# A change to a kernel

A Trainium2 kernel in Tile for eight cores. Each change is traced through the code before it is run; then its result is given, and at the end why.

## The reference

~~~python
import jax
import jax.numpy as jnp
from jax import lax
import numpy as np
D_MODEL = 1024
BATCH = 1
SEQ = 512
DEPTH = 1
CHUNK = 64
Q_BLOCK = 128
EPS = 1e-6
H_M = 4
W_M = D_MODEL // 2
DH_M = W_M // H_M
CONV_K = 4
H_F = 8
W_F = D_MODEL // 2
DH_F = W_F // H_F
D_FF = (8 * D_MODEL + 3 * 256 - 1) // (3 * 256) * 256
IN_SIZES = (W_M, W_M, W_M, W_M, H_M, H_M, W_F, W_F, W_F, H_F, D_MODEL, D_MODEL)
N_IN = sum(IN_SIZES)
MF_OFF = 4 * W_M + H_M
FF_OFF = 4 * W_M + 2 * H_M + 3 * W_F
kernel_name = "hybrid_mlstm_fox_block"
def rmsnorm(x, g):
    xf = x.astype(jnp.float32)
    y = xf * lax.rsqrt(jnp.mean(xf * xf, axis=-1, keepdims=True) + EPS)
    return (y * g.astype(jnp.float32)).astype(x.dtype)
def split_heads(t, n_heads):
    b, s, _ = t.shape
    return t.reshape(b, s, n_heads, -1).transpose(0, 2, 1, 3)
def merge_heads(t):
    b, h, s, d = t.shape
    return t.transpose(0, 2, 1, 3).reshape(b, s, h * d)
def causal_depthwise_conv(u, w, b):
    y = lax.conv_general_dilated(
        u, w[:, None, :].astype(u.dtype), window_strides=(1,),
        padding=[(CONV_K - 1, 0)], dimension_numbers=("NWC", "WIO", "NWC"),
        feature_group_count=u.shape[-1])
    return y + b.astype(u.dtype)
def mlstm_chunkwise(q, k, v, log_i, log_f):
    bsz, nh, s, d = q.shape
    nc = s // CHUNK
    def to_chunks(t):
        t = t.reshape(bsz, nh, nc, CHUNK, *t.shape[3:])
        return jnp.moveaxis(t, 2, 0)
    causal = jnp.tril(jnp.ones((CHUNK, CHUNK), dtype=bool))
    def step(carry, inp):
        c_mat, n_vec, m_prev = carry
        qc, kc, vc, ic, fc = inp
        b = jnp.cumsum(fc, axis=-1)
        log_d = jnp.where(causal, b[..., :, None] - b[..., None, :] + ic[..., None, :], -jnp.inf)
        m_inter = b + m_prev[..., None]
        m_t = jnp.maximum(m_inter, jnp.max(log_d, axis=-1))
        a = jnp.exp(m_inter - m_t)
        s_qk = jnp.einsum("bhtd,bhsd->bhts", qc, kc) * jnp.exp(log_d - m_t[..., None])
        num = a[..., None] * jnp.einsum("bhtk,bhkv->bhtv", qc, c_mat) + jnp.einsum("bhts,bhsv->bhtv", s_qk, vc)
        den = a * jnp.einsum("bhtk,bhk->bht", qc, n_vec) + jnp.sum(s_qk, axis=-1)
        h = num / jnp.maximum(jnp.abs(den), jnp.exp(-m_t))[..., None]
        b_last = b[..., -1]
        log_w = b_last[..., None] - b + ic
        m_new = jnp.maximum(b_last + m_prev, jnp.max(log_w, axis=-1))
        decay = jnp.exp(b_last + m_prev - m_new)
        w = jnp.exp(log_w - m_new[..., None])
        c_new = decay[..., None, None] * c_mat + jnp.einsum("bhs,bhsk,bhsv->bhkv", w, kc, vc)
        n_new = decay[..., None] * n_vec + jnp.einsum("bhs,bhsk->bhk", w, kc)
        return (c_new, n_new, m_new), h
    init = (jnp.zeros((bsz, nh, d, d), jnp.float32),
            jnp.zeros((bsz, nh, d), jnp.float32),
            jnp.zeros((bsz, nh), jnp.float32))
    _, hs = lax.scan(step, init, (to_chunks(q), to_chunks(k), to_chunks(v),
                                  to_chunks(log_i), to_chunks(log_f)))
    return jnp.moveaxis(hs, 0, 2).reshape(bsz, nh, s, d)
def forgetting_attention(q, k, v, log_f):
    s = q.shape[2]
    scale = q.shape[-1] ** -0.5
    cum = jnp.cumsum(log_f, axis=-1)
    outs = []
    for blk in range(s // Q_BLOCK):
        lo = blk * Q_BLOCK
        hi = lo + Q_BLOCK
        logits = (jnp.einsum("bhtd,bhsd->bhts", q[:, :, lo:hi], k[:, :, :hi]) * scale
                  + (cum[:, :, lo:hi, None] - cum[:, :, None, :hi]))
        mask = (lo + jnp.arange(Q_BLOCK))[:, None] >= jnp.arange(hi)[None, :]
        p = jax.nn.softmax(jnp.where(mask, logits, -jnp.inf), axis=-1)
        outs.append(jnp.einsum("bhts,bhsd->bhtd", p, v[:, :, :hi]))
    return jnp.concatenate(outs, axis=2)
def swiglu(h, w_gate, w_up, w_down):
    return (jax.nn.silu(h @ w_gate) * (h @ w_up)) @ w_down
def setup_float32(seed: int = 0) -> dict:
    key = jax.random.key(0)
    ks = jax.random.split(key, 16)
    def dense(k, shape, fan_in):
        return jax.random.normal(k, shape, jnp.float32) * fan_in ** -0.5
    def gain(k, shape):
        return 1.0 + 0.02 * jax.random.normal(k, shape, jnp.float32)
    x = jax.random.normal(ks[0], (BATCH, SEQ, D_MODEL), jnp.float32)
    norm1_g = gain(ks[1], (DEPTH, D_MODEL))
    w_in = dense(ks[2], (DEPTH, D_MODEL, N_IN), D_MODEL)
    b_in = 0.02 * jax.random.normal(ks[3], (DEPTH, N_IN), jnp.float32)
    b_in = b_in.at[:, MF_OFF:MF_OFF + H_M].add(jnp.linspace(3.0, 6.0, H_M))
    b_in = b_in.at[:, FF_OFF:FF_OFF + H_F].add(jnp.linspace(2.0, 6.0, H_F))
    conv_w = dense(ks[4], (DEPTH, CONV_K, 2 * W_M), CONV_K)
    conv_b = 0.02 * jax.random.normal(ks[5], (DEPTH, 2 * W_M), jnp.float32)
    mlstm_norm_g = gain(ks[6], (DEPTH, W_M))
    w_br_mlstm = dense(ks[7], (DEPTH, W_M, D_MODEL), W_M)
    w_br_fox = dense(ks[8], (DEPTH, W_F, D_MODEL), W_F)
    w_out = dense(ks[9], (DEPTH, D_MODEL, D_MODEL), D_MODEL)
    norm2_g = gain(ks[10], (DEPTH, D_MODEL))
    w_gate = dense(ks[11], (DEPTH, D_MODEL, D_FF), D_MODEL)
    w_up = dense(ks[12], (DEPTH, D_MODEL, D_FF), D_MODEL)
    w_down = dense(ks[13], (DEPTH, D_FF, D_MODEL), D_FF)
    norm_f_g = gain(ks[14], (D_MODEL,))
    return {"x": x, "norm1_g": norm1_g, "w_in": w_in, "b_in": b_in,
            "conv_w": conv_w, "conv_b": conv_b, "mlstm_norm_g": mlstm_norm_g,
            "w_br_mlstm": w_br_mlstm, "w_br_fox": w_br_fox, "w_out": w_out,
            "norm2_g": norm2_g, "w_gate": w_gate, "w_up": w_up, "w_down": w_down,
            "norm_f_g": norm_f_g}
def reference_float32(x, norm1_g, w_in, b_in, conv_w, conv_b, mlstm_norm_g, w_br_mlstm,
              w_br_fox, w_out, norm2_g, w_gate, w_up, w_down, norm_f_g):
    f32 = jnp.float32
    split_points = np.cumsum(IN_SIZES)[:-1].tolist()
    for l in range(DEPTH):
        h = rmsnorm(x, norm1_g[l])
        z = h @ w_in[l] + b_in[l]
        mq, mk, mv, mo, mi, mf, fq, fk, fv, ff, gm, gf = jnp.split(z, split_points, axis=-1)
        qk = jax.nn.silu(causal_depthwise_conv(jnp.concatenate([mq, mk], axis=-1), conv_w[l], conv_b[l]))
        mq, mk = qk[..., :W_M], qk[..., W_M:]
        hm = mlstm_chunkwise(
            split_heads(mq, H_M).astype(f32),
            split_heads(mk, H_M).astype(f32) * DH_M ** -0.5,
            split_heads(mv, H_M).astype(f32),
            mi.astype(f32).transpose(0, 2, 1),
            jax.nn.log_sigmoid(mf.astype(f32)).transpose(0, 2, 1))
        hm = hm * lax.rsqrt(jnp.mean(hm * hm, axis=-1, keepdims=True) + EPS)
        y_m = (merge_heads(hm) * mlstm_norm_g[l].astype(f32)
               * jax.nn.sigmoid(mo.astype(f32))).astype(x.dtype)
        hf = forgetting_attention(
            split_heads(fq, H_F).astype(f32),
            split_heads(fk, H_F).astype(f32),
            split_heads(fv, H_F).astype(f32),
            jax.nn.log_sigmoid(ff.astype(f32)).transpose(0, 2, 1))
        y_f = merge_heads(hf).astype(x.dtype)
        mix = jax.nn.sigmoid(gm) * (y_m @ w_br_mlstm[l]) + jax.nn.sigmoid(gf) * (y_f @ w_br_fox[l])
        x = x + mix @ w_out[l]
        x = x + swiglu(rmsnorm(x, norm2_g[l]), w_gate[l], w_up[l], w_down[l])
    return rmsnorm(x, norm_f_g)
_drawn_inputs = setup_float32
def setup_float32(seed=0):
    import zlib
    import numpy as np
    out = dict(_drawn_inputs(seed))
    spreads = {}
    factors = {'norm1_g': 4.34,
     'conv_b': 52.859,
     'mlstm_norm_g': 8.0,
     'norm2_g': 4.102,
     'norm_f_g': 8.235}
    for name, (base, spread) in spreads.items():
        noise = np.random.default_rng([zlib.crc32(name.encode()), seed]).standard_normal(out[name].shape)
        drawn = base * np.exp(spread * noise) if base else spread * noise
        out[name] = jnp.asarray(drawn.astype(out[name].dtype))
    for name, factor in factors.items():
        out[name] = (out[name] * factor).astype(out[name].dtype)
    return out
def setup_inputs():
    return {k: jnp.asarray(v).astype(jnp.bfloat16) for k, v in setup_float32(0).items()}
def reference(**inputs):
    out = reference_float32(**{k: v.astype(jnp.float32) for k, v in inputs.items()})
    return jax.tree.map(lambda v: v.astype(jnp.bfloat16), out)
~~~

## The kernel

This version passes the check below. Parts that the changes do not touch are left out, as marked.

~~~python
from contextlib import ExitStack
from concourse import mybir
import concourse.bass as bass
A = mybir.ActivationFunctionType
OP = mybir.AluOpType
AX = mybir.AxisListType
BF = mybir.dt.bfloat16
F32 = mybir.dt.float32
EPS = 1e-6
NEG = -1e30
def input_shard_spec():
    return {
        "w_gate": (None, None, ("core_a", "core_b", "hbm")),
        "w_up": (None, None, ("core_a", "core_b", "hbm")),
        "w_down": (None, ("core_a", "core_b", "hbm"), None),
    }
def kernel(tc, ins, outs):
    nc = tc.nc
    out = outs[0]
    x = ins["x"]
    V, S, P, T = nc.vector, nc.scalar, nc.gpsimd, nc.tensor
    ds = bass.ds
    with tc.sbuf_pool(name="sb", bufs=1) as pool, tc.psum_pool(name="ps", bufs=6) as pp, ExitStack() as stack, \
            tc.manual_schedule(engines={mybir.EngineType.PE, mybir.EngineType.Activation, mybir.EngineType.DVE, mybir.EngineType.Pool}):
        def sb(shape, dt, name):
            return pool.tile(shape, dt, name=name)
        def bank(name, dt=F32, tag="b"):
            return pp.tile([128, 512 if dt == F32 else 1024], dt, name=name, tag=tag, bufs=6 if tag == "b" else 1)
        NLE, SILU, EXPS = "natural_log_exp_and_others", "silu_and_others", "exp_and_others"
# ... lines 30 to 56 left out
        nrm2 = sb([8, 128], BF, "nrm2")
# ... lines 58 to 63 left out
        xres = sb([64, 1024], BF, "xres")
# ... lines 65 to 74 left out
        wga = sb([128, 8, 352], BF, "wga")
        wup = sb([128, 8, 352], BF, "wup")
# ... lines 77 to 87 left out
        wz = sb([128, 512], BF, "wz")
        V.memset(wz[:], 0.0)
        dum = bank("dum", tag="d")
        def warm(n):
            for _ in range(n):
                T.matmul(dum[:], lhsT=wz[:, 0:128], rhs=wz[:], start=True, stop=True)
        ident = sb([128, 128], BF, "ident")
        P.affine_select(ident[:], wz[:, 0:128], pattern=[[-1, 128]], compare_op=OP.not_equal, fill=1.0, base=0, channel_multiplier=1)
        epsc = sb([128, 1], F32, "epsc")
        V.memset(epsc[:], EPS)
        onesf = sb([128, 1], F32, "onesf")
        V.memset(onesf[:], 1.0)
        ones = sb([128, 512], BF, "ones")
        V.memset(ones[:], 1.0)
        onesb = ones[0:1, 0:128]
# ... lines 103 to 106 left out
        qa = sb([128, 512], BF, "qa")
        ka = sb([128, 512], BF, "ka")
# ... lines 109 to 111 left out
        P.memset(ka[96:100, :], 1.0)
        maskN = sb([128, 128], BF, "maskN")
        P.affine_select(maskN[:], wz[:, 0:128], pattern=[[-1, 128]], compare_op=OP.is_ge, fill=NEG, base=0, channel_multiplier=1)
        maskT = sb([128, 128], BF, "maskT")
        P.affine_select(maskT[:], wz[:, 0:128], pattern=[[1, 128]], compare_op=OP.is_ge, fill=NEG, base=0, channel_multiplier=-1)
        zrow = sb([1, 512], F32, "zrow")
        P.memset(zrow[:], 0.0)
        vf = sb([128, 4, 65], BF, "vf")
        vm = sb([128, 4, 129], BF, "vm")
# ... lines 121 to 125 left out
        gtr = [sb([128, 8, 64], BF, "gtf"), sb([128, 8, 64], BF, "gtm")]
        h2a = [sb([128, 2, 8, 64], BF, f"h2a{p_}") for p_ in range(4)]
        rsa = sb([128, 8, 64], F32, "rsa")
# ... lines 129 to 135 left out
        nsem = [0]
        def exchange(dst, src, **kw):
            s_ = sem[nsem[0]]
            nsem[0] += 1
            inc = cc.remote_dma_broadcast_einops(dst, src, remote_sem=s_, **kw)
            cc.wait_inc(s_, inc, acquire=[dst])
        def exchange_y(n, src):
            tp = bank(f"yp{n}", BF)
            for i in range(4):
                T.transpose(tp[0:64, i * 128:(i + 1) * 128], src[:, i, :], ident[:])
            V.tensor_copy(yT[n][:], tp[0:64, 0:512])
            exchange(yr[n][:], yT[n][:], rearrange="R (j a) (S t) -> S (R a) j t", sizes=dict(a=16, t=64))
# ... lines 148 to 150 left out
        for nme, off, n in (("mi", pidp // 2 + 2048, 1), ("mf", pidp // 2 + 2052, 1), ("ff", pidp + 3592, 1),
                            ("fq", pidp * 64 + 2056, 64), ("fk", pidp * 64 + 2568, 64),
                            ("mq", (pidp // 2) * 128, 128), ("mk", (pidp // 2) * 128 + 512, 128),
                            ("fv", pidp * 64 + 3080, 64), ("mv", (pidp // 2) * 128 + 1024, 128), ("mo", pidp * 64 + 1536, 64),
                            ("gm", pidp * 128 + 3600, 128), ("gf", pidp * 128 + 4624, 128)):
            if nme == "fv":
                cv = sb([4, 2, 128], BF, "cv")
                cbr = sb([1, 2, 128], BF, "cbr")
                for qk in range(2):
                    P.tensor_copy(cv[:, qk, :], cvw[:, ds((pidp // 2) * 128 + 512 * qk, 128)])
                    P.tensor_copy(cbr[:, qk, :], cvb[:, ds((pidp // 2) * 128 + 512 * qk, 128)])
            P.tensor_copy(brow[0:1, o:o + n], ball[0:1, ds(off, n)])
            seg[nme] = o
            o += n
        misc = bank("misc", tag="g")
        warm(3)
        T.matmul(misc[:, 0:8], lhsT=nrm[:], rhs=ident[0:8, 0:8], start=True, stop=True)
        g1 = sb([128, 8], F32, "g1")
# ... lines 169 to 172 left out
        gpv = misc[:, 16:28].rearrange("p (b c) -> p b c", c=3)
        def gate_cols(i):
            for k in range(8):
                T.matmul(gpv[:, i, :], lhsT=hT[:, k, i * 128:(i + 1) * 128], rhs=wg3[:, k, :], start=(k == 0), stop=(k == 7))
        zf = bank("zf")
        def zf_part(h):
            for k in range(8):
                T.matmul(zf[:, h * 256:(h + 1) * 256], lhsT=wfqk[:, k, :], rhs=hT[:, k, h * 256:(h + 1) * 256], start=(h == 0 and k == 0), stop=False)
# ... lines 181 to 194 left out
        rs = sb([128, 4], F32, "rs")
# ... lines 196 to 213 left out
        rbp = bank("rbp")
        def rs_rows():
            for i in range(4):
                for h_, part_ in enumerate((rsh, rsl)):
                    T.matmul(rbp[:, i * 128:(i + 1) * 128], lhsT=part_[:, i:i + 1].broadcast_to([128, 128]), rhs=ident[:], start=(h_ == 0), stop=(h_ == 1))
        def bias_cols():
            for qk in range(2):
                T.matmul(misc[:, 40 + 4 * qk:44 + 4 * qk], lhsT=cv[:, qk, :], rhs=ident[0:4, 0:4], start=True, stop=True)
                T.matmul(misc[:, 52 + qk:53 + qk], lhsT=cbr[0:1, qk, :], rhs=onesb[0:1, 0:1], start=True, stop=True)
            for j, nme in enumerate(("mq", "mk", "gf", "gm")):
                T.matmul(misc[:, 48 + j:49 + j], lhsT=brow[0:1, seg[nme]:seg[nme] + 128], rhs=onesb[0:1, 0:1], start=True, stop=True)
# ... lines 225 to 243 left out
        V.tensor_sub(lsp[:, 1, :], lsf, lsp[:, 0, :])
        def proj(dst, w, nme=None, mid=None):
            for k in range(8):
                T.matmul(dst[:], lhsT=w[:, k, :], rhs=hT[:, k, :], start=(k == 0), stop=(k == 7 and nme is None))
                if mid and k in mid:
                    mid[k]()
            if nme:
                T.matmul(dst[:], lhsT=brow[0:1, seg[nme]:seg[nme] + 128], rhs=ivr[0:1, :], start=False, stop=True)
        cp = misc[:, 32:40]
        def cumsum():
            for h_ in range(2):
                T.matmul(cp[:, 0:8], lhsT=tri[:], rhs=lsp[:, h_, :], start=(h_ == 0), stop=False)
            for h_ in range(2):
                for c in (2, 4, 6):
                    T.matmul(cp[:, c:8], lhsT=ones[:, 0:128], rhs=lsp[:, h_, 0:8 - c], start=False, stop=(h_ == 1 and c == 6))
# ... lines 259 to 264 left out
        rows = bank("rows")
        def splits():
            for i in range(4):
                T.matmul(splp[64:67, i * 128:(i + 1) * 128], lhsT=spl[:, i, :], rhs=ident[:], start=True, stop=True)
            for i in range(4):
                T.matmul(rows[0:1, i * 128:(i + 1) * 128], lhsT=spn[:, i:i + 1], rhs=ident[:], start=True, stop=True)
        def zq(k0, k1):
            for k in range(k0, k1):
                T.matmul(zp0[:], lhsT=wmq[:, k, :], rhs=hT[:, k, :], start=(k == 0), stop=(k == 7))
# ... lines 274 to 284 left out
        V.scalar_tensor_tensor(rem[:], cum[:, :, 1], -1.0, spl[:, :, 0], OP.mult, OP.subtract)
        V.tensor_copy(spl[:, :, 1], rem[:])
        V.tensor_sub(spl[:, :, 2], rem[:], spl[:, :, 1])
        zq(2, 7)
        splits()
        zq(7, 8)
        bias_cols()
        V.scalar_tensor_tensor(qa[0:64, :], zf[0:64, :], 0.125, rsb[0:64, :], OP.mult, OP.mult)
        V.tensor_tensor(ka[0:64, :], zf[64:128, :], rsb[64:128, :], OP.mult)
        cols = sb([128, 14], F32, "cols")
        S.activation(cols[:], misc[:, 40:54], A.Copy)
        diag = sb([128, 8, 128], BF, "diag")
        sw = sb([128, 2, 3], F32, "sw")
        cb = sb([128, 2], F32, "cb")
        gb2 = sb([128, 2], F32, "gb2")
        tv = cols[:, 0:8].rearrange("p (q j) -> p q j", q=2)
        for j in range(4):
            P.tensor_scalar(diag[:, j, :], ident[:], cols[:, j:j + 1], None, OP.mult)
        P.tensor_tensor(sw[:, :, 0:2], tv[:, :, 0:2], tv[:, :, 2:4], OP.add)
# ... lines 304 to 312 left out
        nM = sb([1, 512], BF, "nM")
        V.tensor_tensor_scan(nM[:], zrow[:], rows[0:1, :], 0.0, OP.min, OP.min)
        V.tensor_tensor(uq[:, 0, 3:515], zp0[:], rsb[:], OP.mult)
        u = sb([128, 4], F32, "u")
        V.tensor_scalar(u[:], nu[:], -1.0, None, OP.mult)
        zp1 = bank("zp1")
        s1 = [bank("s1a"), bank("s1b"), bank("s1c")]
        reg = {3: (0, 0), 2: (1, 0), 0: (1, 384), 1: (2, 0)}
        nm = sb([128, 4], BF, "nm")
        def scores():
            for i in (3, 1, 2, 0):
                b, c = reg[i]
                n = 128 * (i + 1)
                T.matmul(s1[b][:, c:c + n], lhsT=qa[0:67, i * 128:(i + 1) * 128], rhs=ka[0:67, 0:n], start=True, stop=False)
                T.matmul(s1[b][:, c + n - 128:c + n], lhsT=ident[:], rhs=maskN[:], start=False, stop=True)
# ... lines 328 to 332 left out
        qkT = sb([128, 2, 512], BF, "qkT")
# ... lines 334 to 336 left out
                T.matmul(cvp[:], lhsT=diag[:, 4 * qk + j, :], rhs=uq[:, qk, j:j + 512], start=(j == 0), stop=(j == 3))
            S.activation(qkT[:, qk, :], cvp[:], A.Silu, bias=cb[:, qk:qk + 1])
        S.preload_act_table_set(EXPS)
        bdm = sb([128, 4, 128], BF, "bdm")
        P.affine_select(bdm[:], wz[:].rearrange("p (b t) -> p b t", b=4), pattern=[[-1, 4], [0, 128]], compare_op=OP.not_equal, fill=1.0, base=-96, channel_multiplier=1)
        pair = sb([128, 128], F32, "pair")
        P.memset(pair[:], 0.0)
        for d in range(-96, 97, 32):
            P.affine_select(pair[:], pair[:], pattern=[[-1, 128]], compare_op=OP.not_equal, fill=1.0, base=d, channel_multiplier=1)
        selu = sb([128, 2, 32], BF, "selu")
        P.memset(selu[:], 0.0)
        for r in range(8):
            P.affine_select(selu[:], selu[:], pattern=[[1, 2], [-1, 32]], compare_op=OP.not_equal, fill=1.0, base=-32 * r, channel_multiplier=2)
        tho = sb([128, 4, 64], BF, "tho")
        rsh5 = sb([128, 4], F32, "rsh5")
        P.tensor_scalar(rsh5[:], rs[:], 0.5, None, OP.mult)
        def vproj(b):
            vp = bank(f"vp{b}")
            vpv = vp[:].rearrange("p (b c) -> p b c", b=2)
            for i in range(2):
                for k in range(8):
                    T.matmul(vpv[:, i, :], lhsT=hT[:, k, (2 * b + i) * 128:(2 * b + i + 1) * 128], rhs=wvo[:, k, :], start=(k == 0), stop=False)
                T.matmul(vpv[:, i, :], lhsT=ivr[0:1, (2 * b + i) * 128:(2 * b + i + 1) * 128], rhs=brow[0:1, seg["fv"]:seg["fv"] + 256], start=False, stop=True)
            return vpv
        def vevac(b, vpv):
            rb = rs[:, 2 * b:2 * b + 2].unsqueeze(2)
            V.tensor_tensor(vf[:, 2 * b:2 * b + 2, 0:64], vpv[:, :, 0:64], rb.broadcast_to([128, 2, 64]), OP.mult)
            V.tensor_tensor(vm[:, 2 * b:2 * b + 2, 0:128], vpv[:, :, 64:192], rb.broadcast_to([128, 2, 128]), OP.mult)
            for i in range(2):
                S.activation(tho[:, 2 * b + i, :], vpv[:, i, 192:256], A.Tanh, scale=rsh5[:, 2 * b + i:2 * b + i + 1])
        mcp = misc[:, 54:58]
        for i in range(4):
            T.matmul(mcp[:, i:i + 1], lhsT=nM[0:1, i * 128:(i + 1) * 128], rhs=onesb[0:1, 0:1], start=True, stop=True)
        vp0 = vproj(0)
        nmp = misc[96:100, 64:192]
        T.matmul(nmp, lhsT=nm[:], rhs=ident[:], start=True, stop=True)
        V.tensor_tensor(qa[96:100, :].rearrange("p (b t) -> p b t", b=4), nmp.unsqueeze(1).broadcast_to([4, 4, 128]), bdm[96:100], OP.mult)
        reg2 = {0: (0, 0), 1: (1, 0), 3: (1, 384), 2: (2, 0)}
        es = sb([128, 3, 512], BF, "es")
        ebs = [bank("e0"), bank("e1"), bank("e2")]
        for bb, js in ((0, (0,)), (1, (1, 3)), (2, (2,))):
            for j in js:
                c = reg2[j][1]
                n = 512 - 128 * j
                T.matmul(ebs[bb][:, c:c + n], lhsT=onesb, rhs=nM[0:1, j * 128:512], start=True, stop=False)
                T.matmul(ebs[bb][:, c:c + 128], lhsT=ident[:], rhs=maskT[:], start=False, stop=True)
            for j in js:
                c = reg2[j][1]
                n = 512 - 128 * j
                S.activation(es[:, bb, c:c + n], ebs[bb][:, c:c + n], A.Exp, bias=u[:, j:j + 1])
        em = sb([128, 4], F32, "em")
        V.tensor_tensor(em[:], mcp, cum[:, :, 0], OP.subtract)
        V.tensor_scalar(em[:], em[:], 40.0, None, OP.min)
        S.activation(em[:], em[:], A.Exp)
        s2 = [bank("s2a"), bank("s2b"), bank("s2c")]
        pt = sb([128, 3, 512], BF, "pt")
        for j in (0, 1, 3, 2):
            bb, c = reg2[j]
            n = 512 - 128 * j
            T.matmul(s2[bb][:, c:c + n], lhsT=ka[0:100, j * 128:(j + 1) * 128], rhs=qa[0:100, j * 128:512], start=True, stop=False)
            T.matmul(s2[bb][:, c:c + 128], lhsT=ident[:], rhs=maskT[:], start=False, stop=True)
        vevac(0, vp0)
        S.activation(pt[:, 0, :], s2[0][:], A.Exp)
        S.activation(pt[:, 1, :], s2[1][:], A.Exp)
        S.activation(pt[:, 2, 0:256], s2[2][:, 0:256], A.Exp)
        wt = sb([128, 3, 512], BF, "wt")
        sms = [bank("sm0"), bank("sm1"), bank("sm2")]
        for bb, js in ((0, (0,)), (1, (1, 3)), (2, (2,))):
            for j in js:
                c = reg2[j][1]
                n = 512 - 128 * j
                T.matmul(sms[bb][:, c:c + n], lhsT=qkT[:, 1, j * 128:(j + 1) * 128], rhs=qkT[:, 0, j * 128:512], start=True, stop=True)
            n = 512 if bb < 2 else 256
            V.scalar_tensor_tensor(wt[:, bb, 0:n], sms[bb][:, 0:n], 128.0 ** -0.5, es[:, bb, 0:n], OP.mult, OP.mult)
        vp1 = vproj(1)
        vevac(1, vp1)
        mgh = sb([128, 64], F32, "mgh")
# ... lines 414 to 417 left out
        gT = sb([128, 2, 512], BF, "gT")
        gtmp = [sb([128, 512], BF, f"gtmp{g}") for g in range(2)]
        gq = [bank("gq0", tag="g"), None]
        def gates(g, k0, k1):
            for k in range(k0, k1):
                T.matmul(gq[g][:], lhsT=wgg[:, k, 128 - 128 * g:256 - 128 * g], rhs=hT[:, k, :], start=(k == 0), stop=(k == 7))
        def half(h):
            return slice(0, 512) if h is None else slice(256 * h, 256 * h + 256)
        def gmul(g, h=None):
            V.tensor_tensor(gtmp[g][:, half(h)], gq[g][:, half(h)], rsb[:, half(h)], OP.mult)
        def gtanh(g, h=None):
            S.activation(gT[:, g, half(h)], gtmp[g][:, half(h)], A.Tanh, scale=0.5, bias=gb2[:, g:g + 1])
        gates(0, 0, 3)
        fo = bank("fo")
        fov = fo[:, 0:260].rearrange("p (b c) -> p b c", c=65)
        for i in range(4):
            for j in range(i + 1):
                b, c = reg2[j]
                cc_ = c + (i - j) * 128
                T.matmul(fov[:, i, :], lhsT=pt[:, b, cc_:cc_ + 128], rhs=vf[:, j, :], start=(j == 0), stop=(j == i))
        fr = sb([128, 4, 1], F32, "fr")
        V.reciprocal(fr[:], fov[:, :, 64:65])
        yf = sb([128, 4, 64], BF, "yf")
        V.tensor_tensor(yf[:], fov[:, :, 0:64], fr[:].broadcast_to([128, 4, 64]), OP.mult)
        mo = [bank("mo0"), bank("mo1")]
        mov = [t[:, 0:258].rearrange("p (b c) -> p b c", c=129) for t in mo]
        dm = sb([128, 4], F32, "dm")
        ssn = sb([128, 4], F32, "ssn")
        for i in range(4):
            for j in range(i + 1):
                b, c = reg2[j]
                cc_ = c + (i - j) * 128
                T.matmul(mov[i // 2][:, i % 2, :], lhsT=wt[:, b, cc_:cc_ + 128], rhs=vm[:, j, :], start=(j == 0), stop=(j == i))
        for b in range(2):
            S.activation(dm[:, 2 * b:2 * b + 2], mov[b][:, :, 128], A.Abs)
            for i in range(2 * b, 2 * b + 2):
# ... lines 454 to 460 left out
        P.tensor_tensor(st[:], st[:], mhalf[:], OP.pow)
        gmul(0)
        gtanh(0)
        xrT = sb([128, 8, 64], BF, "xrT")
        xtp = bank("xtp", BF)
        for k in range(8):
            T.transpose(xtp[:, k * 64:(k + 1) * 64], xres[:, k * 128:(k + 1) * 128], ident[0:64, 0:64])
        S.activation(xrT[:].rearrange("p k t -> p (k t)"), xtp[:, 0:512], A.Copy)
        g2p = bank("g2p")
        T.matmul(g2p[:, 0:8], lhsT=nrm2[:], rhs=ident[0:8, 0:8], start=True, stop=True)
        g2 = sb([128, 8], F32, "g2")
        V.tensor_copy(g2[:], g2p[:, 0:8])
        ym = sb([128, 4, 64], BF, "ym")
        for i in range(4):
            V.scalar_tensor_tensor(ym[:, i, :], mov[i // 2][:, i % 2, ds((pidv % 2) * 64, 64)], st[:, i:i + 1], go[:, i, :], OP.mult, OP.mult)
        gq[1] = bank("gq1")
        gates(1, 0, 8)
        exchange_y(1, ym)
        exchange(gtr[0][:], gT[:, 0, :], rearrange="R c (S t) -> S c R t", sizes=dict(t=64))
        for h in range(2):
            gmul(1, h)
        for h in range(2):
            gtanh(1, h)
        exchange(gtr[1][:], gT[:, 1, :], rearrange="R c (S t) -> S c R t", sizes=dict(t=64))
        S.preload_act_table_set(NLE)
        for k in range(8):
            S.activation(wga[:, k, :], wga[:, k, :], A.Copy, scale=g2[:, k:k + 1])
        wbr = [wbf, wbm]
        ops_ = [bank("op0"), bank("op1")]
        opv = [t[:, 0:256].rearrange("p (k t) -> p k t", k=4) for t in ops_]
        pm = [sb([128, 8, 64], F32 if g == 0 else BF, f"pm{g}") for g in range(2)]
        for g in range(2):
            bp = bank(f"bp{g}")
            bpv = bp[:].rearrange("p (k t) -> p k t", k=8)
            for k in range(8):
                for j in range(4):
                    T.matmul(bpv[:, k, :], lhsT=wbr[g][:, j, k * 128:(k + 1) * 128], rhs=yr[g][:, j, :], start=(j == 0), stop=(j == 3))
            for hf in range(2):
                kk = slice(4 * hf, 4 * hf + 4)
                V.scalar_tensor_tensor(pm[g][:, kk, :], gtr[g][:, kk, :], 1.0, bpv[:, kk, :], OP.add, OP.mult)
                if g == 1:
                    V.tensor_tensor(pm[1][:, kk, :], pm[1][:, kk, :], pm[0][:, kk, :], OP.add)
        for k in range(6):
            V.tensor_scalar(wup[:, k, :], wup[:, k, :], g2[:, k:k + 1], None, OP.mult)
        for hf in range(2):
            for n in range(8):
                for k in range(4 * hf, 4 * hf + 4):
                    T.matmul(opv[n // 4][:, n % 4, :], lhsT=wo[:, k, n * 128:(n + 1) * 128], rhs=pm[1][:, k, :], start=(k == 0 and n % 4 == 0), stop=(k == 7 and n % 4 == 3))
        x2h = sb([128, 8, 64], BF, "x2h")
        for p_ in range(4):
            kk = slice(2 * p_, 2 * p_ + 2)
            V.scalar_tensor_tensor(x2h[:, kk, :], opv[p_ // 2][:, 2 * (p_ % 2):2 * (p_ % 2) + 2], 0.5, xrT[:, kk, :], OP.mult, OP.add)
            exchange(h2a[p_][:], x2h[:, kk, :], repeat="R p k t -> S p k R t")
        for k in range(6, 8):
            V.tensor_scalar(wup[:, k, :], wup[:, k, :], g2[:, k:k + 1], None, OP.mult)
        x2f = sb([128, 512], F32, "x2f")
        x2l = sb([128, 8, 64], BF, "x2l")
        x2fv = x2f[:].rearrange("p (k t) -> p k t", k=8)
        for p_ in range(2):
            kk = slice(4 * p_, 4 * p_ + 4)
            V.scalar_tensor_tensor(x2fv[:, kk, :], opv[p_], 0.5, xrT[:, kk, :], OP.mult, OP.add)
        sq2 = sb([128, 8, 64], BF, "sq2")
        S.activation(sq2[:].rearrange("p k t -> p (k t)"), x2f[:], A.Square)
        warm(3)
        small = bank("small")
        for k in range(8):
            T.matmul(small[:, 0:64], lhsT=ones[:, 0:128], rhs=sq2[:, k, :], start=(k == 0), stop=(k == 7))
        v2 = sb([128, 64], F32, "v2")
        rs2 = sb([128, 64], F32, "rs2")
        S.activation(v2[:], small[:, 0:64], A.Ln, bias=epsc[:], scale=1.0 / 1024)
        S.activation(rs2[:], v2[:], A.Exp, scale=-0.5)
        S.preload_act_table_set(SILU)
        V.tensor_tensor(x2l[:].rearrange("p k t -> p (k t)"), x2f[:], x2h[:].rearrange("p k t -> p (k t)"), OP.subtract)
        exchange(rsa[:], rs2[:], repeat="R p t -> S p R t")
        rsaf = rsa[:].rearrange("p r t -> p (r t)")
        accs = [bank("acc0", tag="g"), bank("acc1", tag="d")]
        for s_, part_ in enumerate((x2h, x2l)):
            for h in range(2):
                for q in range(2):
                    for c in range(4):
                        T.matmul(accs[h][32 * c:32 * c + 32, q * 128:q * 128 + 128], lhsT=part_[:, 2 * c + q, :].rearrange("p (u h) -> p h u", h=2)[:, h], rhs=ident[:], start=(s_ == 0 and q == 0), stop=False)
        hh = [sb([128, 512], BF, f"hh{b}") for b in range(3)]
        gs = [sb([128, 512], F32, f"gs{b}") for b in range(3)]
        gub = [(bank(f"gb{b}"), bank(f"ub{b}")) for b in range(3)]
        sl = [sb([128, 512], BF, f"sl{b}") for b in range(3)]
        nb = (128, 128, 96)
        for p_ in range(4):
            for gu in range(2):
                for b in range(3):
                    n = nb[b]
                    t, w = gub[b][gu], (wga, wup)[gu]
                    for kk in range(2):
                        k = 2 * p_ + kk
                        T.matmul(t[0:n, :], lhsT=w[:, k, b * 128:b * 128 + n], rhs=h2a[p_][:, kk].rearrange("p r t -> p (r t)"), start=(p_ == 0 and kk == 0), stop=(p_ == 3 and kk == 1))
                    if p_ == 3 and gu == 0:
                        V.tensor_tensor(gs[b][0:n, :], t[0:n, :], rsaf[0:n, :], OP.mult)
                        S.activation(sl[b][0:n, :], gs[b][0:n, :], A.Silu)
                    elif p_ == 3:
                        V.tensor_tensor(hh[b][0:n, :], t[0:n, :], sl[b][0:n, :], OP.mult)
        S.preload_act_table_set(NLE)
        small = bank("rc")
        for i in range(4):
            T.matmul(small[:, i:i + 1], lhsT=rsaf[0:1, :].rearrange("p (m i) -> p i m", i=4)[:, i], rhs=onesf[0:1, 0:1], start=True, stop=True)
        r4 = sb([128, 4], F32, "r4")
        V.tensor_copy(r4[:], small[:, 0:4])
        pieces = [(i, c, c + 512, c == 0) for i in (0, 2, 1) for c in (0, 512)]
        pieces += [(3, 0, 512, True), (3, 512, 768, False), (3, 768, 1024, True)]
        dps = {}
        def down(e, bs):
            i, c0, c1, _ = e
            if e not in dps:
                dps[e] = bank(f"dp{i}{c0}")
            for b in bs:
                n = nb[b]
                lh = hh[b][0:n, :].rearrange("p (m i) -> p i m", i=4)[:, i]
                T.matmul(dps[e][:, 0:c1 - c0], lhsT=lh, rhs=wdn[0:n, b, c0:c1], start=(b == 0), stop=(b == 2))
# ... lines 577 to 608 left out
~~~

## The check

Each version is built for the chip and then run in the instruction-level simulator with its race detector on. The run must end, and the outputs must be finite and agree with the reference within bounds. A version can fail by a data race, a semaphore race, a deadlock, NaN or inf, wrong values, a read of memory that it has not written, or a refusal by the build. The simulator fills memory that was never written with NaN and refuses most reads of bytes that still belong to an earlier tile. Tile gives a tile its slot at its first write; tiles of one tag take their slots in the order in which the code first writes them, while other ready work may be reordered; a deadlock over slots is found when the kernel is built. The race detector takes semaphore waits and drains, with what follows from them, as order. Queue order serves between TensorE's matmuls and transposes, except in the row-tile case below; on another engine it does not order a compute instruction's write after an earlier compute instruction's read, whatever the distance. It also counts as data races, when nothing orders them, two engines on one PSUM bank and 32-partition quadrant, reads included; two matmuls from different row tiles of one tiling mode into one bank and quadrant; and two Pool instructions in which different Q7 cores both read or both write the same 16 partitions, the cores being counted from each operand's start partition. A wait on an engine's compute instruction covers its earlier compute instructions. Most reads of SBUF or PSUM bytes last written under another tensor's name are refused, padding included.

## Change 1, to the kernel above

~~~diff
--- before.py
+++ after.py
@@ -112,8 +112,6 @@
         P.memset(ka[96:100, :], 1.0)
         maskN = sb([128, 128], BF, "maskN")
         P.affine_select(maskN[:], wz[:, 0:128], pattern=[[-1, 128]], compare_op=OP.is_ge, fill=NEG, base=0, channel_multiplier=1)
-        maskT = sb([128, 128], BF, "maskT")
-        P.affine_select(maskT[:], wz[:, 0:128], pattern=[[1, 128]], compare_op=OP.is_ge, fill=NEG, base=0, channel_multiplier=-1)
         zrow = sb([1, 512], F32, "zrow")
         P.memset(zrow[:], 0.0)
         vf = sb([128, 4, 65], BF, "vf")
@@ -154,6 +152,12 @@
                             ("fv", pidp * 64 + 3080, 64), ("mv", (pidp // 2) * 128 + 1024, 128), ("mo", pidp * 64 + 1536, 64),
                             ("gm", pidp * 128 + 3600, 128), ("gf", pidp * 128 + 4624, 128)):
             if nme == "fv":
+                bdm = sb([128, 4, 128], BF, "bdm")
+                P.affine_select(bdm[:], wz[:].rearrange("p (b t) -> p b t", b=4), pattern=[[-1, 4], [0, 128]], compare_op=OP.not_equal, fill=1.0, base=-96, channel_multiplier=1)
+                pair = sb([128, 128], F32, "pair")
+                P.memset(pair[:], 0.0)
+                for d in range(-96, 97, 32):
+                    P.affine_select(pair[:], pair[:], pattern=[[-1, 128]], compare_op=OP.not_equal, fill=1.0, base=d, channel_multiplier=1)
                 cv = sb([4, 2, 128], BF, "cv")
                 cbr = sb([1, 2, 128], BF, "cbr")
                 for qk in range(2):
@@ -162,6 +166,10 @@
             P.tensor_copy(brow[0:1, o:o + n], ball[0:1, ds(off, n)])
             seg[nme] = o
             o += n
+        selu = sb([128, 2, 32], BF, "selu")
+        P.memset(selu[:], 0.0)
+        for r in range(8):
+            P.affine_select(selu[:], selu[:], pattern=[[1, 2], [-1, 32]], compare_op=OP.not_equal, fill=1.0, base=-32 * r, channel_multiplier=2)
         misc = bank("misc", tag="g")
         warm(3)
         T.matmul(misc[:, 0:8], lhsT=nrm[:], rhs=ident[0:8, 0:8], start=True, stop=True)
@@ -285,10 +293,11 @@
         V.scalar_tensor_tensor(rem[:], cum[:, :, 1], -1.0, spl[:, :, 0], OP.mult, OP.subtract)
         V.tensor_copy(spl[:, :, 1], rem[:])
         V.tensor_sub(spl[:, :, 2], rem[:], spl[:, :, 1])
-        zq(2, 7)
+        zq(2, 3)
+        bias_cols()
+        zq(3, 7)
         splits()
         zq(7, 8)
-        bias_cols()
         V.scalar_tensor_tensor(qa[0:64, :], zf[0:64, :], 0.125, rsb[0:64, :], OP.mult, OP.mult)
         V.tensor_tensor(ka[0:64, :], zf[64:128, :], rsb[64:128, :], OP.mult)
         cols = sb([128, 14], F32, "cols")
@@ -297,6 +306,8 @@
         sw = sb([128, 2, 3], F32, "sw")
         cb = sb([128, 2], F32, "cb")
         gb2 = sb([128, 2], F32, "gb2")
+        rsh5 = sb([128, 4], F32, "rsh5")
+        P.tensor_scalar(rsh5[:], rs[:], 0.5, None, OP.mult)
         tv = cols[:, 0:8].rearrange("p (q j) -> p q j", q=2)
         for j in range(4):
             P.tensor_scalar(diag[:, j, :], ident[:], cols[:, j:j + 1], None, OP.mult)
@@ -337,26 +348,16 @@
                 T.matmul(cvp[:], lhsT=diag[:, 4 * qk + j, :], rhs=uq[:, qk, j:j + 512], start=(j == 0), stop=(j == 3))
             S.activation(qkT[:, qk, :], cvp[:], A.Silu, bias=cb[:, qk:qk + 1])
         S.preload_act_table_set(EXPS)
-        bdm = sb([128, 4, 128], BF, "bdm")
-        P.affine_select(bdm[:], wz[:].rearrange("p (b t) -> p b t", b=4), pattern=[[-1, 4], [0, 128]], compare_op=OP.not_equal, fill=1.0, base=-96, channel_multiplier=1)
-        pair = sb([128, 128], F32, "pair")
-        P.memset(pair[:], 0.0)
-        for d in range(-96, 97, 32):
-            P.affine_select(pair[:], pair[:], pattern=[[-1, 128]], compare_op=OP.not_equal, fill=1.0, base=d, channel_multiplier=1)
-        selu = sb([128, 2, 32], BF, "selu")
-        P.memset(selu[:], 0.0)
-        for r in range(8):
-            P.affine_select(selu[:], selu[:], pattern=[[1, 2], [-1, 32]], compare_op=OP.not_equal, fill=1.0, base=-32 * r, channel_multiplier=2)
         tho = sb([128, 4, 64], BF, "tho")
-        rsh5 = sb([128, 4], F32, "rsh5")
-        P.tensor_scalar(rsh5[:], rs[:], 0.5, None, OP.mult)
-        def vproj(b):
+        def vproj(b, mid=None):
             vp = bank(f"vp{b}")
             vpv = vp[:].rearrange("p (b c) -> p b c", b=2)
             for i in range(2):
                 for k in range(8):
                     T.matmul(vpv[:, i, :], lhsT=hT[:, k, (2 * b + i) * 128:(2 * b + i + 1) * 128], rhs=wvo[:, k, :], start=(k == 0), stop=False)
                 T.matmul(vpv[:, i, :], lhsT=ivr[0:1, (2 * b + i) * 128:(2 * b + i + 1) * 128], rhs=brow[0:1, seg["fv"]:seg["fv"] + 256], start=False, stop=True)
+                if i == 0 and mid:
+                    mid()
             return vpv
         def vevac(b, vpv):
             rb = rs[:, 2 * b:2 * b + 2].unsqueeze(2)
@@ -367,38 +368,39 @@
         mcp = misc[:, 54:58]
         for i in range(4):
             T.matmul(mcp[:, i:i + 1], lhsT=nM[0:1, i * 128:(i + 1) * 128], rhs=onesb[0:1, 0:1], start=True, stop=True)
-        vp0 = vproj(0)
+        T.matmul(misc[:, 58:66], lhsT=nrm2[:], rhs=ident[0:8, 0:8], start=True, stop=True)
+        eb = bank("eb")
+        T.matmul(eb[:], lhsT=onesb, rhs=nM[0:1, :], start=True, stop=True)
         nmp = misc[96:100, 64:192]
-        T.matmul(nmp, lhsT=nm[:], rhs=ident[:], start=True, stop=True)
+        vp0 = vproj(0, lambda: T.matmul(nmp, lhsT=nm[:], rhs=ident[:], start=True, stop=True))
         V.tensor_tensor(qa[96:100, :].rearrange("p (b t) -> p b t", b=4), nmp.unsqueeze(1).broadcast_to([4, 4, 128]), bdm[96:100], OP.mult)
+        g2 = sb([128, 8], F32, "g2")
+        V.tensor_copy(g2[:], misc[:, 58:66])
         reg2 = {0: (0, 0), 1: (1, 0), 3: (1, 384), 2: (2, 0)}
         es = sb([128, 3, 512], BF, "es")
-        ebs = [bank("e0"), bank("e1"), bank("e2")]
-        for bb, js in ((0, (0,)), (1, (1, 3)), (2, (2,))):
-            for j in js:
-                c = reg2[j][1]
-                n = 512 - 128 * j
-                T.matmul(ebs[bb][:, c:c + n], lhsT=onesb, rhs=nM[0:1, j * 128:512], start=True, stop=False)
-                T.matmul(ebs[bb][:, c:c + 128], lhsT=ident[:], rhs=maskT[:], start=False, stop=True)
-            for j in js:
-                c = reg2[j][1]
-                n = 512 - 128 * j
-                S.activation(es[:, bb, c:c + n], ebs[bb][:, c:c + n], A.Exp, bias=u[:, j:j + 1])
+        def causal(t, j):
+            b, c = reg2[j]
+            P.affine_select(t[:, b, c:c + 128], t[:, b, c:c + 128], pattern=[[1, 128]], compare_op=OP.is_ge, fill=0.0, base=0, channel_multiplier=-1)
+        for j in (0, 1, 3, 2):
+            b, c = reg2[j]
+            S.activation(es[:, b, c:c + 512 - 128 * j], eb[:, j * 128:512], A.Exp, bias=u[:, j:j + 1])
+            causal(es, j)
         em = sb([128, 4], F32, "em")
         V.tensor_tensor(em[:], mcp, cum[:, :, 0], OP.subtract)
         V.tensor_scalar(em[:], em[:], 40.0, None, OP.min)
-        S.activation(em[:], em[:], A.Exp)
         s2 = [bank("s2a"), bank("s2b"), bank("s2c")]
         pt = sb([128, 3, 512], BF, "pt")
         for j in (0, 1, 3, 2):
             bb, c = reg2[j]
             n = 512 - 128 * j
-            T.matmul(s2[bb][:, c:c + n], lhsT=ka[0:100, j * 128:(j + 1) * 128], rhs=qa[0:100, j * 128:512], start=True, stop=False)
-            T.matmul(s2[bb][:, c:c + 128], lhsT=ident[:], rhs=maskT[:], start=False, stop=True)
+            T.matmul(s2[bb][:, c:c + n], lhsT=ka[0:100, j * 128:(j + 1) * 128], rhs=qa[0:100, j * 128:512], start=True, stop=True)
         vevac(0, vp0)
-        S.activation(pt[:, 0, :], s2[0][:], A.Exp)
-        S.activation(pt[:, 1, :], s2[1][:], A.Exp)
-        S.activation(pt[:, 2, 0:256], s2[2][:, 0:256], A.Exp)
+        for bb, js in ((0, (0,)), (1, (1, 3)), (2, (2,))):
+            n = 512 if bb < 2 else 256
+            S.activation(pt[:, bb, 0:n], s2[bb][:, 0:n], A.Exp)
+            for j in js:
+                causal(pt, j)
+        S.activation(em[:], em[:], A.Exp)
         wt = sb([128, 3, 512], BF, "wt")
         sms = [bank("sm0"), bank("sm1"), bank("sm2")]
         for bb, js in ((0, (0,)), (1, (1, 3)), (2, (2,))):
@@ -461,30 +463,18 @@
         P.tensor_tensor(st[:], st[:], mhalf[:], OP.pow)
         gmul(0)
         gtanh(0)
-        xrT = sb([128, 8, 64], BF, "xrT")
-        xtp = bank("xtp", BF)
-        for k in range(8):
-            T.transpose(xtp[:, k * 64:(k + 1) * 64], xres[:, k * 128:(k + 1) * 128], ident[0:64, 0:64])
-        S.activation(xrT[:].rearrange("p k t -> p (k t)"), xtp[:, 0:512], A.Copy)
-        g2p = bank("g2p")
-        T.matmul(g2p[:, 0:8], lhsT=nrm2[:], rhs=ident[0:8, 0:8], start=True, stop=True)
-        g2 = sb([128, 8], F32, "g2")
-        V.tensor_copy(g2[:], g2p[:, 0:8])
         ym = sb([128, 4, 64], BF, "ym")
         for i in range(4):
             V.scalar_tensor_tensor(ym[:, i, :], mov[i // 2][:, i % 2, ds((pidv % 2) * 64, 64)], st[:, i:i + 1], go[:, i, :], OP.mult, OP.mult)
+        exchange(gtr[0][:], gT[:, 0, :], rearrange="R c (S t) -> S c R t", sizes=dict(t=64))
         gq[1] = bank("gq1")
         gates(1, 0, 8)
+        gmul(1, 0)
         exchange_y(1, ym)
-        exchange(gtr[0][:], gT[:, 0, :], rearrange="R c (S t) -> S c R t", sizes=dict(t=64))
-        for h in range(2):
-            gmul(1, h)
+        gmul(1, 1)
         for h in range(2):
             gtanh(1, h)
         exchange(gtr[1][:], gT[:, 1, :], rearrange="R c (S t) -> S c R t", sizes=dict(t=64))
-        S.preload_act_table_set(NLE)
-        for k in range(8):
-            S.activation(wga[:, k, :], wga[:, k, :], A.Copy, scale=g2[:, k:k + 1])
         wbr = [wbf, wbm]
         ops_ = [bank("op0"), bank("op1")]
         opv = [t[:, 0:256].rearrange("p (k t) -> p k t", k=4) for t in ops_]
@@ -495,12 +485,21 @@
             for k in range(8):
                 for j in range(4):
                     T.matmul(bpv[:, k, :], lhsT=wbr[g][:, j, k * 128:(k + 1) * 128], rhs=yr[g][:, j, :], start=(j == 0), stop=(j == 3))
+            if g == 0:
+                xrT = sb([128, 8, 64], BF, "xrT")
+                xtp = bank("xtp", BF)
+                for k in range(8):
+                    T.transpose(xtp[:, k * 64:(k + 1) * 64], xres[:, k * 128:(k + 1) * 128], ident[0:64, 0:64])
+                S.activation(xrT[:].rearrange("p k t -> p (k t)"), xtp[:, 0:512], A.Copy)
+                S.preload_act_table_set(NLE)
+                for k in range(8):
+                    S.activation(wga[:, k, :], wga[:, k, :], A.Copy, scale=g2[:, k:k + 1])
             for hf in range(2):
                 kk = slice(4 * hf, 4 * hf + 4)
                 V.scalar_tensor_tensor(pm[g][:, kk, :], gtr[g][:, kk, :], 1.0, bpv[:, kk, :], OP.add, OP.mult)
                 if g == 1:
                     V.tensor_tensor(pm[1][:, kk, :], pm[1][:, kk, :], pm[0][:, kk, :], OP.add)
-        for k in range(6):
+        for k in range(3):
             V.tensor_scalar(wup[:, k, :], wup[:, k, :], g2[:, k:k + 1], None, OP.mult)
         for hf in range(2):
             for n in range(8):
@@ -511,8 +510,6 @@
             kk = slice(2 * p_, 2 * p_ + 2)
             V.scalar_tensor_tensor(x2h[:, kk, :], opv[p_ // 2][:, 2 * (p_ % 2):2 * (p_ % 2) + 2], 0.5, xrT[:, kk, :], OP.mult, OP.add)
             exchange(h2a[p_][:], x2h[:, kk, :], repeat="R p k t -> S p k R t")
-        for k in range(6, 8):
-            V.tensor_scalar(wup[:, k, :], wup[:, k, :], g2[:, k:k + 1], None, OP.mult)
         x2f = sb([128, 512], F32, "x2f")
         x2l = sb([128, 8, 64], BF, "x2l")
         x2fv = x2f[:].rearrange("p (k t) -> p k t", k=8)
@@ -521,48 +518,55 @@
             V.scalar_tensor_tensor(x2fv[:, kk, :], opv[p_], 0.5, xrT[:, kk, :], OP.mult, OP.add)
         sq2 = sb([128, 8, 64], BF, "sq2")
         S.activation(sq2[:].rearrange("p k t -> p (k t)"), x2f[:], A.Square)
-        warm(3)
         small = bank("small")
-        for k in range(8):
-            T.matmul(small[:, 0:64], lhsT=ones[:, 0:128], rhs=sq2[:, k, :], start=(k == 0), stop=(k == 7))
-        v2 = sb([128, 64], F32, "v2")
-        rs2 = sb([128, 64], F32, "rs2")
-        S.activation(v2[:], small[:, 0:64], A.Ln, bias=epsc[:], scale=1.0 / 1024)
-        S.activation(rs2[:], v2[:], A.Exp, scale=-0.5)
-        S.preload_act_table_set(SILU)
-        V.tensor_tensor(x2l[:].rearrange("p k t -> p (k t)"), x2f[:], x2h[:].rearrange("p k t -> p (k t)"), OP.subtract)
-        exchange(rsa[:], rs2[:], repeat="R p t -> S p R t")
-        rsaf = rsa[:].rearrange("p r t -> p (r t)")
         accs = [bank("acc0", tag="g"), bank("acc1", tag="d")]
-        for s_, part_ in enumerate((x2h, x2l)):
+        def acc_part(s_, part_):
             for h in range(2):
                 for q in range(2):
                     for c in range(4):
                         T.matmul(accs[h][32 * c:32 * c + 32, q * 128:q * 128 + 128], lhsT=part_[:, 2 * c + q, :].rearrange("p (u h) -> p h u", h=2)[:, h], rhs=ident[:], start=(s_ == 0 and q == 0), stop=False)
+        acc_part(0, x2h)
+        V.tensor_tensor(x2l[:].rearrange("p k t -> p (k t)"), x2f[:], x2h[:].rearrange("p k t -> p (k t)"), OP.subtract)
+        for k in range(3, 8):
+            V.tensor_scalar(wup[:, k, :], wup[:, k, :], g2[:, k:k + 1], None, OP.mult)
+        rsaf = rsa[:].rearrange("p r t -> p (r t)")
+        def row_scales():
+            for k in range(8):
+                T.matmul(small[:, 0:64], lhsT=ones[:, 0:128], rhs=sq2[:, k, :], start=(k == 0), stop=(k == 7))
+            v2 = sb([128, 64], F32, "v2")
+            rs2 = sb([128, 64], F32, "rs2")
+            S.activation(v2[:], small[:, 0:64], A.Ln, bias=epsc[:], scale=1.0 / 1024)
+            S.activation(rs2[:], v2[:], A.Exp, scale=-0.5)
+            S.preload_act_table_set(SILU)
+            exchange(rsa[:], rs2[:], repeat="R p t -> S p R t")
         hh = [sb([128, 512], BF, f"hh{b}") for b in range(3)]
         gs = [sb([128, 512], F32, f"gs{b}") for b in range(3)]
         gub = [(bank(f"gb{b}"), bank(f"ub{b}")) for b in range(3)]
         sl = [sb([128, 512], BF, f"sl{b}") for b in range(3)]
         nb = (128, 128, 96)
-        for p_ in range(4):
-            for gu in range(2):
-                for b in range(3):
-                    n = nb[b]
-                    t, w = gub[b][gu], (wga, wup)[gu]
-                    for kk in range(2):
-                        k = 2 * p_ + kk
-                        T.matmul(t[0:n, :], lhsT=w[:, k, b * 128:b * 128 + n], rhs=h2a[p_][:, kk].rearrange("p r t -> p (r t)"), start=(p_ == 0 and kk == 0), stop=(p_ == 3 and kk == 1))
-                    if p_ == 3 and gu == 0:
-                        V.tensor_tensor(gs[b][0:n, :], t[0:n, :], rsaf[0:n, :], OP.mult)
-                        S.activation(sl[b][0:n, :], gs[b][0:n, :], A.Silu)
-                    elif p_ == 3:
-                        V.tensor_tensor(hh[b][0:n, :], t[0:n, :], sl[b][0:n, :], OP.mult)
+        order = [(p_, gu, b) for p_ in range(2) for gu in range(2) for b in range(3)]
+        order += [(p_, 0, b) for p_ in (2, 3) for b in range(3)] + [(p_, 1, b) for b in range(3) for p_ in (2, 3)]
+        for e in order:
+            p_, gu, b = e
+            n = nb[b]
+            t, w = gub[b][gu], (wga, wup)[gu]
+            for kk in range(2):
+                k = 2 * p_ + kk
+                T.matmul(t[0:n, :], lhsT=w[:, k, b * 128:b * 128 + n], rhs=h2a[p_][:, kk].rearrange("p r t -> p (r t)"), start=(p_ == 0 and kk == 0), stop=(p_ == 3 and kk == 1))
+            if e == (0, 0, 2):
+                row_scales()
+            elif e == (0, 1, 2):
+                acc_part(1, x2l)
+                r4 = sb([128, 4], F32, "r4")
+                rsd = sb([128, 4, 128], F32, "rsd")
+                V.tensor_tensor(rsd[:], rsaf.rearrange("p (m i) -> p i m", i=4), ident[:].unsqueeze(1).broadcast_to([128, 4, 128]), OP.mult)
+                V.tensor_reduce(r4[:], rsd[:], AX.X, OP.add)
+            elif p_ == 3 and gu == 0:
+                V.tensor_tensor(gs[b][0:n, :], t[0:n, :], rsaf[0:n, :], OP.mult)
+                S.activation(sl[b][0:n, :], gs[b][0:n, :], A.Silu)
+            elif p_ == 3:
+                V.tensor_tensor(hh[b][0:n, :], t[0:n, :], sl[b][0:n, :], OP.mult)
         S.preload_act_table_set(NLE)
-        small = bank("rc")
-        for i in range(4):
-            T.matmul(small[:, i:i + 1], lhsT=rsaf[0:1, :].rearrange("p (m i) -> p i m", i=4)[:, i], rhs=onesf[0:1, 0:1], start=True, stop=True)
-        r4 = sb([128, 4], F32, "r4")
-        V.tensor_copy(r4[:], small[:, 0:4])
         pieces = [(i, c, c + 512, c == 0) for i in (0, 2, 1) for c in (0, 512)]
         pieces += [(3, 0, 512, True), (3, 512, 768, False), (3, 768, 1024, True)]
         dps = {}
~~~

### Trace

1. The diff in order.
 - `maskT` goes (256 bytes per partition).
 - `bdm`, `pair` and `selu` move up the Pool queue, as does `rsh5`.
 - `bias_cols()` moves between `zq(2, 3)` and `zq(3, 7)`.
 - `vproj` gains a callback, `mid`, run after its first row block.
 - `g2`'s matmul moves from bank `g2p` to `misc[:, 58:66]`; the `nmp` matmul runs inside `vproj(0)`.
 - `ebs` (three banks, masked) becomes one bank `eb`; masking of `es` and `pt` becomes `causal`, on Pool after the Exp.
 - The `xrT` transposes, the `wga` scaling and the gate exchange change places.
 - `small`, `accs` and `rsa` are reordered; `r4` comes from `rsd` on Vector; the gate/up loop takes a new order.

2. The moved constants. `bdm` reads `wz`, memset near the top; `pair` and `selu` are memset before their selects. All operands start at partition 0 in full height, so each Q7 core meets only its own 16 partitions. `rsh5` reads `rs`, whose writer sits in left-out lines before both the old and the new place; `rs` is already declared ahead. The first reader of `rsh5` is `vevac`, later. These names are written before use.

3. `bias_cols` writes `misc` columns 40:54, and `cols` reads `misc[:, 40:54]` after it. Columns: 40 to 47 for the taps, 48 to 51 for four biases, 52 and 53 for the conv bias. Between, `splits` writes `splp` and `rows`, other tensors. `cv`, `cbr` and `brow` were written on Pool at the segment loop. Nothing overlaps.

4. Columns of `misc` after that. `mcp = misc[:, 54:58]` takes 54, 55, 56, 57. The new `T.matmul(misc[:, 58:66], lhsT=nrm2[:], rhs=ident[0:8, 0:8], start=True, stop=True)` takes 58 to 65 on all 128 partitions. `nmp = misc[96:100, 64:192]` takes 64 to 191 on partitions 96 to 99. Question: do the two meet? Columns 64 and 65 belong to both, on partitions 96, 97, 98, 99.

5. Order of the accesses at the overlap. The code issues the `nrm2` matmul, then `eb`, then `vproj(0, lambda: T.matmul(nmp, lhsT=nm[:], rhs=ident[:], start=True, stop=True))`. In `vproj`, i = 0 runs eight k steps and the bias matmul, then `mid()` writes `nmp`. After `vproj` come the `qa[96:100]` product and only then `V.tensor_copy(g2[:], misc[:, 58:66])`. Could the copy come before `nmp`? It is traced after it, so on the overlapping bytes it is a read after that write, and Tile orders it behind the write. The Trainium skill's TensorE page says matmuls start and complete in program order, so `nmp` lands after the `nrm2` result.

6. What the overlap holds. `nmp` has `start=True`; the Trainium skill's PSUM page says such a matmul overwrites the elements it addresses and clears only bits elsewhere. So columns 58 to 63 keep their gains everywhere, and columns 64 and 65 keep theirs on partitions outside 96 to 99. On those four partitions they hold `nm` transposed: row 96+i, column 64 is `nm[0, i]`, column 65 is `nm[1, i]`. Thus `g2[96:100, 6]` and `g2[96:100, 7]` are eight values from the attention row offsets instead of `norm2_g`.

7. Does a later line repair it? `g2` has this one writer; the old `g2p` block is removed. It scales `wga[:, k, :]` for k = 0 to 7, and `wup` for k = 0 to 2 and then 3 to 7. At k = 6 and 7, partitions 96 to 99 are features 6·128+96 to 6·128+99 and 7·128+96 to 7·128+99. Eight of 1024 feature rows in both the gate and the up weights get a foreign factor, on every core.

8. Size of the error. The lines filling `nm` are left out; its use in `qa[96:100]` against the ones in `ka[96:100]` makes it the softmax offset per row, a negated maximum by its role. With `norm1_g` scaled by 4.34, q and k have spread near 4.3, so q·k/8 over 64 dims has spread near 19, and a row maximum is typically tens. The right gain is near 4.1. A factor of about ten on eight rows gives about 8·100 = 800 against 1016 for the other rows in the variance of each gate and up sum. That is no rounding difference.

9. Overflow in the unmasked Exp. Previously NEG was added before Exp. Now `es` and `pt` take raw upper-triangle values, and log-gate sums over 127 steps can pass 88, so infinities may be written there. `causal` selects with `fill=0.0` instead of multiplying, so the values read later are 0. Its operand is square [128, 128] per j; with pattern +1 and multiplier −1 it keeps t ≥ s, as `maskT` did. No infinity reaches an output by this path; the stated test is on outputs, though a check along the way would see it.

10. Slots of tag "b" at the end. First writes run gb0, gb1, gb2, small, ub0, ub1, ub2: seven for six slots. Is that a cycle? `small` is read last by the Ln, which needs only `sq2` and the eight matmuls ahead of ub0. Slots come from a free pool, so ub2 takes `small`'s slot. `row_scales` closes before ub2's first write, and gb0 need not be freed.

11. `r4`. `rsd[p, i, m] = rsaf[p, 4m+i]·ident[p, m]`; the reduce over m leaves `rsaf[p, 4p+i]`. The all-ones matmul makes every partition equal, so this matches the old row-0 gather. `acc_part(0)` still starts each group before `acc_part(1)`, and `x2l` is written before its read. The swapped exchanges take semaphore indices alike on all cores.

12. Weighing. The overlap of `misc` columns 64 and 65 is certain on every schedule and ordered, so it makes neither a race nor an unwritten read; the values are finite. The possible infinities of step 9 rank below, being overwritten before use. The forecast is a run that ends with finite outputs differing from the reference beyond the bounds.

Verdict before the run: it gives wrong values (chance of passing: 4 in 100).

### Result

The version produced NaN or inf.

~~~text
concourse.bass_interp.WorkerFailure: Worker process crashed during simulation: 1 (exit code 1), 2 (exit code 1), 3 (exit code 1), 4 (exit code 1), 5 (exit code 1), 6 (exit code 1), 7 (exit code 1)
Worker 1 raised bass_rust.NonfiniteError: dt.float32@eb_590_set:[[512, 128], [1, 512]]_acted has 73 nonfinite elements, 0.11138916015625%
(The other workers' errors are in this exception's `raised`, and on stderr.)
~~~

## Trying a fix

Worker 1 reports 73 nonfinite elements; at 0.11138916015625% that is 73 of 128·512, so the instruction is the Exp of eb for j = 0, the only one with 512 columns. Step 9 saw the overflow but ranked it harmless. The Exp forms nM[t] + u[s]. Since nM is a running minimum, the sum stays near or below 0 for t ≥ s, but above the diagonal gate sums can lift it past 88. causal(es, j) selects only after the infinity is written. The removed maskT matmuls had prevented this; pt lost them too. A repair must bound each exponent first. A Vector minimum at 80 leaves causal entries alone and keeps one bank eb and the Pool masks. Steps 4 to 6 hold: nmp must leave misc columns 64 and 65.

~~~diff
--- before.py
+++ after.py
@@ -372,5 +372,5 @@
         eb = bank("eb")
         T.matmul(eb[:], lhsT=onesb, rhs=nM[0:1, :], start=True, stop=True)
-        nmp = misc[96:100, 64:192]
+        nmp = misc[96:100, 66:194]
         vp0 = vproj(0, lambda: T.matmul(nmp, lhsT=nm[:], rhs=ident[:], start=True, stop=True))
         V.tensor_tensor(qa[96:100, :].rearrange("p (b t) -> p b t", b=4), nmp.unsqueeze(1).broadcast_to([4, 4, 128]), bdm[96:100], OP.mult)
@@ -379,4 +379,5 @@
         reg2 = {0: (0, 0), 1: (1, 0), 3: (1, 384), 2: (2, 0)}
         es = sb([128, 3, 512], BF, "es")
+        esclamp = sb([128, 3, 512], F32, "esclamp")
         def causal(t, j):
             b, c = reg2[j]
@@ -384,5 +385,6 @@
         for j in (0, 1, 3, 2):
             b, c = reg2[j]
-            S.activation(es[:, b, c:c + 512 - 128 * j], eb[:, j * 128:512], A.Exp, bias=u[:, j:j + 1])
+            V.tensor_scalar(esclamp[:, b, c:c + 512 - 128 * j], eb[:, j * 128:512], u[:, j:j + 1], 80.0, OP.add, OP.min)
+            S.activation(es[:, b, c:c + 512 - 128 * j], esclamp[:, b, c:c + 512 - 128 * j], A.Exp)
             causal(es, j)
         em = sb([128, 4], F32, "em")
@@ -398,4 +400,5 @@
         for bb, js in ((0, (0,)), (1, (1, 3)), (2, (2,))):
             n = 512 if bb < 2 else 256
+            V.tensor_scalar(s2[bb][:, 0:n], s2[bb][:, 0:n], 80.0, None, OP.min)
             S.activation(pt[:, bb, 0:n], s2[bb][:, 0:n], A.Exp)
             for j in js:
~~~

Exp of 80 is about 5.5e34, finite in fp32 and bf16, and causal replaces those entries by 0. nmp now begins at column 66, so all of g2 keeps its gains. The risks are 6 KiB per partition for esclamp, a left-out use of misc columns 192 and 193, and a later fault hidden so far. Releasing eb now waits for Vector, but vp0 and the three s2 banks should find other slots. A pass is likely. Chance of passing: 77 in 100.

The patched version was refused by the build.

~~~text
ValueError: Not enough space for pool "sb" with 208.5 kb per partition, max_allocated=0 in MemoryType.SB. There was 207.8740234375 kb per partition left
Pool allocated at kernel.py:23
~~~

### A second try, on top of the first

The run does not judge the first cause: the build stopped before the simulator, because the patch fell short on space. Pool "sb" wants 208.5 kb per partition and 207.8740234375 kb were left, so it is 0.6259765625 kb over, about 641 bytes. The first try added one tile to that pool, esclamp, [128, 3, 512] in F32: 3·512·4 = 6144 bytes, or 6 kb, so the version before it needed 202.5 kb. The pool has bufs=1, and each name holds its own slot. A repair has to free at least 641 bytes. The clamped exponents of one j are read by one Exp and are dead after it, so 512 columns suffice for all four. That is 2 kb, for a total of 204.5 kb, and every exponent still passes the minimum in fp32.

~~~diff
--- before.py
+++ after.py
@@ -379,5 +379,5 @@
         reg2 = {0: (0, 0), 1: (1, 0), 3: (1, 384), 2: (2, 0)}
         es = sb([128, 3, 512], BF, "es")
-        esclamp = sb([128, 3, 512], F32, "esclamp")
+        esclamp = sb([128, 512], F32, "esclamp")
         def causal(t, j):
             b, c = reg2[j]
@@ -385,6 +385,6 @@
         for j in (0, 1, 3, 2):
             b, c = reg2[j]
-            V.tensor_scalar(esclamp[:, b, c:c + 512 - 128 * j], eb[:, j * 128:512], u[:, j:j + 1], 80.0, OP.add, OP.min)
-            S.activation(es[:, b, c:c + 512 - 128 * j], esclamp[:, b, c:c + 512 - 128 * j], A.Exp)
+            V.tensor_scalar(esclamp[:, 0:512 - 128 * j], eb[:, j * 128:512], u[:, j:j + 1], 80.0, OP.add, OP.min)
+            S.activation(es[:, b, c:c + 512 - 128 * j], esclamp[:, 0:512 - 128 * j], A.Exp)
             causal(es, j)
         em = sb([128, 4], F32, "em")
~~~

At 204.5 kb the pool fits with over 3 kb to spare. Each Vector write of esclamp waits for the Exp that read it, an order that Tile supplies; that Exp depends only on earlier Vector work, so no cycle arises. The clamps of es and pt and the shift of nmp stay as in the first try, still untested. What remains is a left-out use of misc columns 192 and 193, or a fault further on. Chance of passing: 80 in 100.

The patched version passed the check.

The run confirms that the patched version builds and passes; it was not run on a chip. The clamps cure the overflow: kept entries lie far below 80 if `spn` and `nu` hold the same row values and `nm` the negated row maxima. `nM` is printed as a running minimum; the lines that fill the other three are left out, so this rests on a guess. The bound for `pt` and the move of `nmp` were not tested alone. Seven Vector instructions come before the Exps, and the one `esclamp` makes each refill wait for the Exp before it. Clamping diagonal blocks alone would suffice.

## Why change 1 failed

The rule comes from the check: it lists NaN or inf as a failure, and the message shows that it tests the result of an instruction on the way, before `causal` writes its 0. The starting kernel added `maskT` in PSUM before Exp.

The eight foreign values in `g2` are a separate fault: a later matmul with `start=True` overwrites the elements it addresses. No run showed it.

On a chip the reported infinities would be replaced by `fill=0.0` before Vector's `wt` product reads them, so only the checker objects.

The trace in hindsight. Step 9 dismissed what decided the case: "No infinity reaches an output by this path; the stated test is on outputs, though a check along the way would see it." The check lists "NaN or inf" as a failure beside its test on outputs, so the second half of that sentence was the one to follow. Step 12 repeats the slip, ranking the infinities below "being overwritten before use". By the order of the code, the Exp of `eb` comes long before the `g2` scaling can change an output, so it is met first.

The size was left at "can pass 88". The printed setup allowed more: `norm1_g` times 4.34 gives gate inputs a spread near 4.3, against a forget bias of 3 for the first head, so 127 steps sum to roughly that limit.

Steps 4 to 7 hold. Step 8's variance estimate was not run. The patched version starts `nmp` at column 66 and does not have that fault.

To carry over. When a mask added before Exp becomes a select after it, bound the raw exponent over the masked entries too: this check rejects an infinity in the result of the Exp even if the next instruction overwrites it.
